# A change to a kernel

A Trainium2 kernel in Tile. Each change is traced through the code before it is run; then its result is given, and at the end why.

## The inputs

From the reference program:

~~~python
D_MODEL = 1024
BATCH = 1
SEQ = 256
DEPTH = 2
CHUNK = 64
EPS = 1e-6
ROPE_BASE = 10000.0
RET_HEADS = 4
RET_DIM = 128
RET_VDIM = 128
ATT_HEADS = 8
ATT_DIM = 64
ATT_LEFT_CHUNKS = 8
REL_CLIP = 128
REL_SIZE = CHUNK - 1 + REL_CLIP + 1
SB_HEADS = 16
SB_DIM = 64
SB_BLOCK = 128
N_EXPERTS = 16
N_GROUPS = 4
TOP_K = 2
D_EXPERT = 512
N_EVEN = (DEPTH + 1) // 2
N_ODD = DEPTH // 2
RET_W = RET_HEADS * RET_DIM
RET_VW = RET_HEADS * RET_VDIM
ATT_W = ATT_HEADS * ATT_DIM
EVEN_IN = 2 * RET_W + 2 * RET_VW + 3 * ATT_W
EVEN_MIX = RET_VW + ATT_W
EVEN_SPLITS = (RET_W, 2 * RET_W, 2 * RET_W + RET_VW, 2 * RET_W + 2 * RET_VW,
               2 * RET_W + 2 * RET_VW + ATT_W, 2 * RET_W + 2 * RET_VW + 2 * ATT_W)
SB_W = SB_HEADS * SB_DIM
ODD_IN = 3 * SB_W
HEAD_DIM = 64
ROPE_DIM = HEAD_DIM // 4
ROPE_THETA = 500000.0
Q_BLOCK = 128
FOX_HEADS = D_MODEL // (2 * HEAD_DIM)
NSA_HEADS = D_MODEL // (2 * HEAD_DIM)
NSA_KV_GROUPS = 2
NSA_HPG = NSA_HEADS // NSA_KV_GROUPS
def setup_inputs(seed=0):
    out = dict(first_inputs(seed))
    for name, value in second_inputs(seed + 1).items():
        if name != "x":
            out[name + "_2"] = value
    return out
def setup_inputs(seed=0):
    import zlib
    import numpy as np
    out = dict(_drawn_inputs(seed))
    spreads = {}
    factors = {'att_q_norm_g': 8.0,
     'att_k_norm_g': 3.837,
     'ev_cmp_pos_k_2': 29.431,
     'ev_cmp_pos_v_2': 4.089,
     'od_lambda_2': 8.0,
     'od_subln_g_2': 64.0,
     'att_rel_bias': 3.241}
    for name, (base, spread) in spreads.items():
        noise = np.random.default_rng([zlib.crc32(name.encode()), seed]).standard_normal(out[name].shape)
        drawn = base * np.exp(spread * noise) if base else spread * noise
        out[name] = __import__('jax').numpy.asarray(drawn.astype(out[name].dtype))
    for name, factor in factors.items():
        out[name] = (out[name] * factor).astype(out[name].dtype)
    return out
~~~

## The kernel

This version passes the check below. Parts that the changes do not touch are left out, as marked.

~~~python
import math
from collections import deque
from contextlib import ExitStack, contextmanager
import numpy as np
import concourse.bass as bass
import concourse.tile as tile
from concourse import mybir
from concourse._compat import with_exitstack
F32 = mybir.dt.float32
F32R = mybir.dt.float32r
BF16 = mybir.dt.bfloat16
I32 = mybir.dt.int32
# ... lines 13 to 17 left out
P = 128
D = 1024
S = 256
KD = 8
# ... lines 22 to 30 left out
_INS = [
    "x", "c", "ada_w", "ada_b", "norm1_g", "norm2_g", "even_w_in", "even_w_out", "att_q_norm_g",
    "att_k_norm_g", "att_rel_bias", "odd_w_in", "odd_w_out", "router_w", "router_b", "exp_w_gate",
    "exp_w_up", "exp_w_down", "mem_2", "positions_2", "sandwich_g_2", "mem_norm_g_2", "ev_w_in_2",
# ... lines 35 to 39 left out
def _pack(parts):
    offs, cols, n = {}, [], 0
    for name, a in parts:
# ... lines 43 to 46 left out
        cols.append(full)
        n += a.shape[1]
    return np.ascontiguousarray(np.concatenate(cols, axis=1)), offs
def shape_constants():
# ... lines 51 to 64 left out
        ("before", np.tile(np.concatenate([np.arange(4)[None, :] > np.arange(4)[:, None],
                                           np.arange(4)[None, :] < np.arange(4)[:, None]], axis=1).reshape(1, 32), (P, 1))),
# ... lines 67 to 69 left out
        ("slots", np.tile(np.arange(1, 257), (P, 1))),
# ... lines 71 to 73 left out
    masks, _ = _pack([
# ... lines 75 to 78 left out
    t = np.arange(S)
# ... lines 80 to 91 left out
    hot = (np.arange(192)[:, None] == idx[None, :]).astype(np.float32)
    first, fo = _pack([
# ... lines 94 to 98 left out
    return {"keep": keep, "masks": masks, "first": first, "hot": np.ascontiguousarray(hot)}, ko, fo
class Net:
    def __init__(self, ctx, tc, I, C, ko, fo):
        self.tc, self.nc, self.I, self.C = tc, tc.nc, I, C
# ... lines 103 to 105 left out
        self.gp = en(tc.tile_pool(name="gp", bufs=1))
        self.ring = en(tc.tile_pool(name="ring", bufs=RING))
        self.hl = en(tc.tile_pool(name="hl", bufs=HL))
        self.sp = en(tc.tile_pool(name="sp", bufs=2))
# ... lines 110 to 115 left out
        self.stream, self.split_units, self.raws, self.live = deque(), deque(), {}, 0
    @contextmanager
    def phase(self, name, ring=0, shared=False):
# ... lines 119 to 132 left out
    def bank(self, shape, name="bk", dt=F32):
        t = self.ps.tile([P, 512], dt, tag="bk", name=name)
        n = int(np.prod(shape[1:]))
        v = t[:, :n]
        if len(shape) == 3:
            v = v.rearrange("p (a b) -> p a b", a=shape[1])
        elif len(shape) == 4:
            v = v.rearrange("p (a b c) -> p a b c", a=shape[1], b=shape[2])
        return v[: shape[0]]
    def tr(self, out, in_):
        n = in_.shape[0]
        self.nc.tensor.transpose(out, in_, self.k("ident")[:n, :n])
    def copy(self, out, in_):
        self.flip ^= 1
        if self.flip:
            self.nc.scalar.copy(out, in_)
        else:
            self.nc.vector.tensor_copy(out, in_)
    def split(self, src, hi, lo):
        self.nc.scalar.copy(hi, src)
# ... lines 153 to 160 left out
    def wsplit(self, src):
# ... lines 162 to 164 left out
        pin(self.nc.scalar.copy(w[:, 0], src))
# ... lines 166 to 171 left out
    def plan_rows(self, W):
        nk, n = W.shape[0] // P, W.shape[1]
        kr, ku = self.cut_rows(nk, n)
        for k in range(0, nk, ku):
            k1 = k // kr * kr
            self.stream.append((W, (W.tensor.name, W.offset, k1), W[P * k1:P * (k1 + kr), :], (slice(None), slice(k - k1, k - k1 + ku))))
    def plan_cols(self, W):
        for b in range(W.shape[1] // P):
            c0 = 256 * (b // 2)
            self.stream.append((W, (W.tensor.name, W.offset, c0), W[:, c0:c0 + 256],
                                (slice(None), slice(None), slice(128 * (b % 2), 128 * (b % 2) + 128))))
    def plan_out(self, W, order=None):
        nk = W.shape[0] // P
        kr = min(nk, 4)
        for k1 in (order or range(0, nk, 2))[::kr // 2]:
            for c in range(2):
                for k0 in range(0, kr, 2):
                    self.stream.append((W, (W.tensor.name, W.offset, k1, c), W[P * k1:P * (k1 + kr), 512 * c:512 * c + 512],
                                        (slice(None), slice(k0, k0 + 2))))
    def plan_ffn(self, l):
        def raw(w, f):
# ... lines 193 to 195 left out
            sl = (slice(None), slice(b, b + 1)) if w == "ffn_wd_2" else \
                (slice(None), slice(None), slice(128 * b, 128 * b + 128))
            self.stream.append((W, (w, l, c0), src, sl))
# ... lines 199 to 204 left out
    def plan(self, on):
        I = self.I
# ... lines 207 to 210 left out
        if on("moe0"):
            self.stream.append(None)
# ... lines 213 to 219 left out
        if on("moe1"):
            self.stream.append(None)
# ... lines 222 to 245 left out
    def split_ahead(self, n):
        while len(self.split_units) < n and self.stream and self.stream[0] is not None \
# ... lines 248 to 251 left out
            self.split_units.append((W, self.wsplit(self.raws[key][sl])))
            self.live += 1
    def prefetch(self, n):
        for W, key, src, sl in list(self.stream)[:n]:
# ... lines 256 to 271 left out
        mm = self.nc.tensor.matmul
        mm(out, lh, rh, start=start, stop=False)
        mm(out, lh, rl, start=False, stop=False)
        mm(out, ll, rh, start=False, stop=stop)
    def run(self, *works):
        for w in works:
            for _ in w:
                self.tick()
    def later(self, n, f):
        self.late.append([n, f])
# ... lines 282 to 294 left out
    def along(self, work, rate=1.0):
        self.light.append([work, 0.0, rate])
# ... lines 297 to 326 left out
    def lin_rows(self, hT, W, evac):
# ... lines 328 to 331 left out
        for t in range(2):
            ps = self.bank([P, n], name="lin")
            for k0 in range(0, nk, ku):
                if t == 0:
                    units.append(self.unit(W))
                wh, wl = units[k0 // ku]
                for k in range(k0, k0 + ku):
                    sl = (slice(None), k, slice(128 * t, 128 * t + 128))
# ... lines 340 to 366 left out
    def hT_tiles(self):
        return (self.htp.tile([P, KD, S], F32R, tag="hThi", name="hThi"),
                self.htp.tile([P, KD, S], F32R, tag="hTlo", name="hTlo"))
# ... lines 370 to 377 left out
    def norm_turn(self, xn, tx, k0):
        ps = self.bank([P, 4, P], name="tr")
        for k in range(4):
            self.tr(ps[:, k, :], xn[:, tx, 128 * (k0 + k):128 * (k0 + k + 1)])
        return ps
    def norm_cols(self, ps, hT, t, k0, A, B=None):
# ... lines 384 to 397 left out
        cols = slice(128 * t, 128 * t + 128)
# ... lines 399 to 411 left out
    def rows_T(self, rows, oT, k0, n, t, scale=None):
# ... lines 413 to 416 left out
        for k in range(n):
            self.tr(ps[:, k, :], rows[:, 128 * k:128 * k + 128])
        sl = (slice(None), slice(k0, k0 + n), slice(128 * t, 128 * t + 128))
        if scale is None:
            nc.scalar.copy(hi[sl], ps)
# ... lines 422 to 427 left out
    def start(self):
        nc, I = self.nc, self.I
# ... lines 430 to 450 left out
        self.tr(pc, cc)
        nc.scalar.activation(self.cT[:, :, 0:1], pc.unsqueeze(2), AF.Silu)
    def biases(self):
        I = self.I
# ... lines 455 to 459 left out
    def turn_vec(self, v, c):
        ps = self.bank([P, P], name="vt")
        self.tr(ps, v)
        self.nc.vector.tensor_copy(c, ps)
    def vectors(self):
        nc, I = self.nc, self.I
# ... lines 466 to 491 left out
    def ada_start(self):
        self.modc, self.moda, self.gate = [], [], {}
        for l in range(2):
            self.modc.append(self.gp.tile([P, 6, 8], F32, name=f"modc{l}"))
            self.moda.append(self.gp.tile([P, 2, 8], F32, name=f"moda{l}"))
# ... lines 497 to 500 left out
    def ada(self, n):
        nc, I = self.nc, self.I
        for l, w, half in [self.ada_todo.popleft() for _ in range(n)]:
            c = 2 * w + half
            if w in (2, 5) and half == 0:
                self.gate[l, w] = self.sp.tile([P, D], F32, tag="gate", name="gate")
                self.tc.keep_in_program_order(
                    nc.gpsimd.dma_start(self.gate[l, w], I["ada_b"][l, D * w:D * w + D].partition_broadcast(P)))
            ps = self.bank([P, 512], name="ada")
            for r in range(2):
                raw = self.load(I["ada_w"][l][512 * r:512 * r + 512, 512 * c:512 * c + 512])
                for j in range(4):
                    nc.tensor.matmul(ps[32 * j:32 * j + 32, :], self.cT[:, 4 * r + j, :], raw[:, j, :],
                                     start=r == 0, stop=r == 1, tile_position=(0, 32 * j))
                yield
            row = self.sp.tile([P, 512], F32, tag="gt", name="adarow")
            self.copy(row, ps)
            self.later(2, lambda l=l, w=w, half=half, row=row: self.ada_out(l, w, half, row))
            yield
    def ada_out(self, l, w, half, row):
        nc = self.nc
        if w in (2, 5):
            g = self.gate[l, w][:, 512 * half:512 * half + 512]
# ... lines 524 to 530 left out
        h = slice(4 * half, 4 * half + 4)
# ... lines 532 to 538 left out
    def out_start(self, oT, W, ks, parts, order=None):
# ... lines 540 to 555 left out
    def out_part(self, t, c, k0):
# ... lines 557 to 561 left out
        for k in range(2):
            sl = (slice(None), k0 + k, slice(128 * t, 128 * t + 128))
# ... lines 564 to 575 left out
    def add_gated(self, gate):
        V = self.nc.vector
        def done(t, ps):
            for c in range(2):
                tmp = self.sp.tile([P, 512], F32, tag="e2", name="gt2")
                sl = slice(512 * c, 512 * c + 512)
                V.tensor_tensor(tmp, ps[c], gate[:, sl], op=ALU.mult)
                V.tensor_tensor(self.x[:, t, sl], self.x[:, t, sl], tmp, op=ALU.add)
        return done
    def post_norm(self, ps, t, gbc):
# ... lines 586 to 591 left out
        for c in range(2):
            tmp.append(self.sp.tile([P, 512], F32, tag="e2", name="gt2"))
# ... lines 594 to 598 left out
    def gain_rows(self, l, s):
        g = self.sp.tile([P, D], F32, tag="gate", name="gain")
# ... lines 601 to 608 left out
    def att_rows(self, ap, qT, kT, more=None, mask=None, scale=1.0, tag=""):
        nc = self.nc
        ps = self.bank([P, 384], name="sc")
        mm = nc.tensor.matmul
# ... lines 613 to 624 left out
        for t, sl in ((0, slice(0, 128)), (1, slice(128, 384))):
# ... lines 626 to 628 left out
    def p_T(self, ap, p, bufs=2):
        ps = self.bank([P, 384], name="pT")
        self.tr(ps[:, 0:128], p[:, 0:128])
        self.tr(ps[:, 128:256], p[:, 128:256])
        self.tr(ps[:, 256:384], p[:, 256:384])
        pT = ap.tile([P, 384], F32, tag="pT", name="pT", bufs=bufs)
        self.copy(pT, ps)
        return pT
    def av_rows(self, o, sl, pT, v, vs):
        mm = self.nc.tensor.matmul
# ... lines 639 to 641 left out
    def weights_rows(self, ap, qT, kT, more=None, mask=None, gate=None):
        V = self.nc.vector
        p, sm = self.att_rows(ap, qT, kT, more, mask)
        V.reciprocal(sm, sm)
        if gate is not None:
            V.tensor_tensor(sm, sm, gate, op=ALU.mult)
        for t, cs in ((0, slice(0, 128)), (1, slice(128, 384))):
            V.tensor_scalar(p[:, cs], p[:, cs], sm[:, t:t + 1], None, op0=ALU.mult)
        return p
    def both(self, o, pT, vs, first=True, last=True):
        for j, (oc, pc) in enumerate(((slice(0, 256), slice(0, 256)), (slice(128, 256), slice(256, 384)))):
            for b in range(2):
                self.nc.tensor.matmul(o[64 * b:64 * b + 64, oc], vs[b][:, j, :], pT[b][:, pc], start=first and j == 0,
                                      stop=last and j == 1, tile_position=(0, 64 * b))
    def finish(self, oT, o, k):
        self.nc.scalar.copy(oT[0][:, k, :], o)
        self.nc.vector.tensor_tensor(oT[1][:, k, :], o, oT[0][:, k, :].bitcast(F32), op=ALU.subtract)
    def rel_setup(self):
        nc, I = self.nc, self.I
        hot = self.sp.tile([96, 2, 384], F32, tag="xn", name="hot", bufs=1)
        self.dma(hot, self.C["hot"].rearrange("(a p) u -> p a u", p=96))
# ... lines 663 to 666 left out
        for a in range(2):
            self.tr(pt[:, a, :], rb[:, 96 * a:96 * a + 96])
# ... lines 669 to 671 left out
        for a in range(2):
            nc.tensor.matmul(pe, rbT[:, a, :], hot[:, a, :], start=a == 0, stop=a == 1)
# ... lines 674 to 677 left out
    def mixer0(self):
        nc, I = self.nc, self.I
        W = I["even_w_in"][0]
        fo = self.fo
        with self.phase("m0") as ap:
            oT = ap.tile([P, KD, S], F32R, name="oTh"), ap.tile([P, KD, S], F32R, name="oTl")
            ft = ap.tile([P, self.C["first"].shape[1]], F32, name="ft")
# ... lines 685 to 705 left out
            self.dma(ft, self.C["first"])
# ... lines 707 to 709 left out
            rqk = ap.tile([P, 2, 4, S], F32, tag="rqk", name="rqk")
# ... lines 711 to 716 left out
            def rotated(dst):
                def evac(t, ps):
# ... lines 719 to 728 left out
                    def turn():
                        pt = self.bank([P, 4, P], name="qT")
                        for h in range(4):
                            self.tr(pt[:, h, :], t1[:, h, :, :].rearrange("p a b -> p (a b)"))
                        self.copy(dst[:, :, 128 * t:128 * t + 128], pt)
                    self.later(4, turn)
                return evac
            def normed(i, g, scale):
                def evac(t, ps):
# ... lines 738 to 747 left out
                    if not att:
                        att["qk"] = self.sp.tile([P, 2, 4, S], F32, tag="xn", name="aqk", bufs=1)
                    def turn():
                        pt = self.bank([P, 4, P], name="aT")
                        for m in range(4):
                            self.tr(pt[:, m, :], qn[:, 2 * m:2 * m + 2, :].rearrange("p a b -> p (a b)"))
# ... lines 754 to 763 left out
            run(lin(hT, cols(2), lambda t, ps: self.copy(rv[:, t, :], ps)))
# ... lines 765 to 776 left out
            def ret_out(h):
                sl = slice(128 * h, 128 * h + 128)
# ... lines 779 to 799 left out
            values = lin(hT, cols(6), lambda t, ps: self.copy(av[:, t, :], ps))
# ... lines 801 to 810 left out
            def out(h):
# ... lines 812 to 814 left out
                o = self.bank([P, S], name="ao")
# ... lines 816 to 822 left out
            self.out_end(self.add_gated(self.gate[0, 2]))
    def moe(self, l):
        nc, I, tc = self.nc, self.I, self.tc
        V = nc.vector
        mm = nc.tensor.matmul
        A, B = self.scale_shift(l, 1)
        with self.phase(f"moe{l}", MOE_RING, True) as mp:
            self.table("sigmoid_and_others")
            rwh, rwl, rbias = self.rwh, self.rwl, self.rbias
            gate = self.gate[l, 5]
# ... lines 833 to 835 left out
            sc = mp.tile([P, 2, 16], F32, name="sc")
            xh = mp.tile([P, 2, D], F32R, name="xh")
            xl = mp.tile([P, 2, D], F32R, name="xl")
            pt = self.bank([P, 2, NE], name="rlT")
            for t in range(2):
                self.run(self.norm_tile(self.x, t, xn, t, hT, t, A, B))
                for c in range(2):
                    sl = (slice(None), t, slice(512 * c, 512 * c + 512))
                    nc.scalar.copy(xh[sl], xn[sl])
                    tc.keep_in_program_order(V.tensor_tensor(xl[sl], xn[sl], xh[sl].bitcast(F32), op=ALU.subtract))
                pl = self.bank([NE, P], name="rl")
                for k in range(KD):
                    ts = (slice(None), k, slice(128 * t, 128 * t + 128))
                    self.mm3(pl, (rwh[:, k, :], rwl[:, k, :]), (hi[ts], lo[ts]), k == 0, k == KD - 1)
                lg = mp.tile([NE, P], F32, tag="lg", name="lg", bufs=2)
                nc.scalar.copy(lg, pl)
                self.tr(pt[:, t, :], lg)
                nc.scalar.activation(sc[:, t, :], pt[:, t, :], AF.Sigmoid)
            sel = mp.tile([P, 2, 16], F32, name="sel")
            V.tensor_tensor(sel, sc, rbias.unsqueeze(1).to_broadcast([P, 2, 16]), op=ALU.add)
            def rank(val, n, nm):
                c = mp.tile([P, n, 4, 8], F32, name=nm + "c")
                own = val.unsqueeze(3).to_broadcast([P, n, 4, 4])
                other = val.unsqueeze(2).to_broadcast([P, n, 4, 4])
                V.tensor_tensor(c[:, :, :, 0:4], other, own, op=ALU.is_gt)
                V.tensor_tensor(c[:, :, :, 4:8], other, own, op=ALU.is_ge)
                m = self.k("before").rearrange("p (a b) -> p a b", a=4).unsqueeze(1).to_broadcast([P, n, 4, 8])
                V.tensor_tensor(c, c, m, op=ALU.mult)
                r = mp.tile([P, n, 4], F32, name=nm + "r")
                V.tensor_reduce(r, c, axis=AX.X, op=ALU.add)
                return r
            sel4 = sel.rearrange("p t (g e) -> p (t g) e", e=4)
            pair = mp.tile([P, 8, 6], F32, name="pair")
            V.tensor_tensor(pair[:, :, 0:3], sel4[:, :, 0:3], sel4[:, :, 1:4], op=ALU.add)
            V.tensor_tensor(pair[:, :, 3:5], sel4[:, :, 0:2], sel4[:, :, 2:4], op=ALU.add)
            V.tensor_tensor(pair[:, :, 5:6], sel4[:, :, 0:1], sel4[:, :, 3:4], op=ALU.add)
            gs = mp.tile([P, 2, 4], F32, name="gs")
            V.tensor_reduce(gs.rearrange("p t g -> p (t g)"), pair, axis=AX.X, op=ALU.max)
            re = rank(sel4, 8, "e")
            rg = rank(gs, 2, "g")
            V.tensor_scalar(re, re, 1.5, None, op0=ALU.is_lt)
            pick = mp.tile([P, 2, 16], BF16, name="pick")
            V.scalar_tensor_tensor(pick.rearrange("p t (g e) -> p (t g) e", e=4),
                                   rg.rearrange("p t g -> p (t g)").unsqueeze(2).to_broadcast([P, 8, 4]), 0.5, re,
                                   op0=ALU.is_lt, op1=ALU.mult)
            pr = self.bank([P, 2, 16], name="pr")
            ones = self.b16["ones"]
            mm(pr[:, 0, :], self.b16["lexc"], pick[:, 0, :], start=True, stop=True)
            mm(pr[:, 1, :], ones, pick[:, 0, :], start=True, stop=False)
            mm(pr[:, 1, :], self.b16["lexc"], pick[:, 1, :], start=False, stop=True)
            rk = mp.tile([P, 2, 16], F32, name="rk")
            V.scalar_tensor_tensor(rk, pr, 1.0, pick, op0=ALU.add, op1=ALU.mult)
            pc = self.bank([1, 16], name="pc")
            mm(pc, ones[:, 0:1], pick[:, 0, :], start=True, stop=False)
            mm(pc, ones[:, 0:1], pick[:, 1, :], start=False, stop=True)
            cnt = mp.tile([1, 8], F32, name="cnt")
            V.tensor_reduce(cnt, pc.rearrange("p (a b) -> p a b", b=2), axis=AX.X, op=ALU.max)
            cnti = mp.tile([1, 8], I32, name="cnti")
            V.tensor_copy(cnti, cnt)
            cs = mp.tile([P, 2, 16], F32, name="cs")
            V.tensor_tensor(cs, sc, pick, op=ALU.mult)
            den = mp.tile([P, 2], F32, name="den")
            V.tensor_reduce(den, cs, axis=AX.X, op=ALU.add)
            V.reciprocal(den, den)
            V.tensor_tensor(cs, cs, den.unsqueeze(2).to_broadcast([P, 2, 16]), op=ALU.mult)
            ch = mp.tile([P, 2, 16], F32R, name="ch")
            cl = mp.tile([P, 2, 16], F32R, name="cl")
            self.split(cs, ch, cl)
            def hot(ps, r):
                n = 2 * len(ps)
                oh = mp.tile([P, 2, n, 64], F32R, tag=f"oh{n}", name="oh")
                io = slots[:, 64 * r:64 * r + 64].unsqueeze(1).to_broadcast([P, n, 64])
                for t in range(2):
                    e = rk[:, t, 2 * ps[0]:2 * ps[0] + n].unsqueeze(2).to_broadcast([P, n, 64])
                    V.tensor_tensor(oh[:, t, :, :], e, io, op=ALU.is_equal)
                return oh.rearrange("p t e s -> p t (e s)")
            def gather(oh):
                n = oh.shape[2]
                if n == 256:
                    whole = self.sp.tile([P, KD, n], F32, tag="xn", name="hg", bufs=1)
                    hg = [whole[:, k, :] for k in range(KD)]
                else:
                    half = [self.sp.tile([P, 4, n], F32, tag="e1", name="hg") for _ in range(2)]
                    hg = [half[k // 4][:, k % 4, :] for k in range(KD)]
                per = 512 // n
                for b0 in range(0, KD, per):
                    ph = self.bank([P, per, n], name="ph")
                    for b in range(per):
                        for i, (t, xx) in enumerate(((0, xh), (0, xl), (1, xh), (1, xl))):
                            mm(ph[:, b, :], xx[:, t, 128 * (b0 + b):128 * (b0 + b) + 128], oh[:, t, :],
                               start=i == 0, stop=i == 3)
                    for b in range(per):
                        k = b0 + b
                        nc.scalar.activation(hg[k], ph[:, b, :], AF.Identity,
                                             scale=A[:, k:k + 1], bias=B[:, k:k + 1])
                return hg
            def up(p, r, W):
                if r or p % 2 == 0:
# ... lines 934 to 944 stand in the diff
                    for k in range(KD):
# ... lines 946 to 993 stand in the diff
                        V.tensor_tensor(self.x[:, t, cs], self.x[:, t, cs], py, op=ALU.add)
            engines = (mybir.EngineType.PE, mybir.EngineType.DVE, mybir.EngineType.Activation)
# ... lines 996 to 1021 stand in the diff
        V, Sc = nc.vector, nc.scalar
        mm = nc.tensor.matmul
        with self.phase("m1") as ap:
            oT = ap.tile([P, KD, S], F32R, name="oTh"), ap.tile([P, KD, S], F32R, name="oTl")
            self.table("natural_log_exp_and_others")
            hT = self.norm_T(self.x, *self.scale_shift(1, 0))
            part = {}
            def dense(g):
                qT = ap.tile([P, 2, S], F32, tag="qT", name="qT", bufs=2)
                kT = ap.tile([P, 2, S], F32, tag="kT", name="kT", bufs=2)
                v = ap.tile([P, 2, 256], F32, tag="v", name="v", bufs=2)
                part[g] = qT, kT, v
                yield from self.lin_rows(hT, W[:, 2048 + 256 * g:2304 + 256 * g], lambda t, ps: self.copy(v[:, t, :], ps))
                yield from self.lin_cols(hT, W[:, 256 * g:256 * g + 256],
                                         lambda b, ps: Sc.activation(qT[:, b, :], ps, AF.Copy, scale=0.125))
                yield from self.lin_cols(hT, W[:, 1024 + 256 * g:1280 + 256 * g], lambda b, ps: self.copy(kT[:, b, :], ps))
                yield from self.ada(2)
            st = {}
            def scores(i):
                if i % 4 == 0:
                    self.drain()
                    if i < 12:
                        self.todo.append(dense(i // 4 + 1))
                    else:
                        self.todo.append(self.out_start(oT, I["odd_w_out"][0], 6, [(0, 0), (0, 1), (1, 0)]))
                b, m = 64 * (i % 2), i % 4 // 2
                qT, kT, _ = part[i // 4]
                q, k = qT[b:b + 64, m, :], kT[b:b + 64, m, :]
                z = self.bank([P, 384], name="z")
                mm(z[:, 0:256], k[:, 0:128], q, start=True, stop=False)
                mm(z[:, 256:384], k[:, 128:256], q[:, 128:256], start=False, stop=False)
                self.add_mask(z, "stick")
                u = ap.tile([P, 384], F32, tag="u", name="u", bufs=4)
                V.tensor_scalar(u, z, 60.0, None, op0=ALU.min)
                Sc.activation(u, u, AF.Exp)
                Sc.activation(u, u, AF.Ln, bias=1.0)
                V.tensor_tensor(u, u, z, op=ALU.max)
                st[i] = z, u
            def sums(i):
                z, u = st[i]
                mm(z[:, 0:256], self.k("nuinc"), u[:, 0:256], start=False, stop=False, skip_group_check=True)
                mm(z[:, 128:256], self.k("nones"), u[:, 256:384], start=False, stop=False, skip_group_check=True)
                mm(z[:, 256:384], self.k("nuinc"), u[:, 256:384], start=False, stop=True, skip_group_check=True)
                a = ap.tile([P, 384], F32, tag="a", name="a", bufs=3)
                Sc.activation(a, z, AF.Exp)
                st[i] = a
            def out(i):
                b, a = 64 * (i % 2), st[i]
                if i % 2 == 0:
                    st["o"] = self.bank([P, 256], name="so")
                o, v = st["o"], part[i // 4][2]
                vs = slice(64 * (i % 4), 64 * (i % 4) + 64)
                mm(o[b:b + 64, :], v[:, 0, vs], a[:, 0:256], start=True, stop=False, tile_position=(0, b))
                mm(o[b:b + 64, 128:256], v[:, 1, vs], a[:, 256:384], start=False, stop=True, tile_position=(0, b))
                if i % 2:
                    Sc.copy(oT[0][:, i // 2, :], o)
                    V.tensor_tensor(oT[1][:, i // 2, :], o, oT[0][:, i // 2, :].bitcast(F32), op=ALU.subtract)
                    self.ready = i // 2 + 1
            self.run(dense(0))
            self.flush()
            self.pipe(16, (scores, sums, out), 1)
            self.drain()
            self.out_end(self.add_gated(self.gate[1, 2]))
    def rope_setup(self):
        nc = self.nc
        V = nc.vector
        with self.tc.tile_pool(name="rp", bufs=1) as rp:
            pi = rp.tile([P, 2], I32, name="pi")
            nc.scalar.dma_start(pi, self.I["positions_2"].rearrange("o (t p) -> p (o t)", p=P))
            pf = rp.tile([P, 2], F32, name="pf")
            V.tensor_copy(pf, pi)
            ang = rp.tile([P, 2, 8], F32, name="ang")
            V.tensor_tensor(ang, pf.unsqueeze(2).to_broadcast([P, 2, 8]),
                            self.k("inv2").unsqueeze(1).to_broadcast([P, 2, 8]), op=ALU.mult)
            two_pi = 2.0 * math.pi
            c1 = 6.28125
            c2 = math.floor((two_pi - c1) * 2 ** 17) / 2 ** 17
            c3 = math.floor((two_pi - c1 - c2) * 2 ** 26) / 2 ** 26
            c4 = two_pi - c1 - c2 - c3
            magic = 1.5 * 2 ** 23
            lim = 3.1415925
            self.trig = []
            for nm, ph in (("cos2", 0.25), ("sin2", 0.0)):
# ... lines 1105 to 1117 left out
                self.trig.append(o)
    def rope_rows(self, view, t, nh):
        V, G = self.nc.vector, self.nc.gpsimd
# ... lines 1121 to 1129 left out
    def mixer2(self):
        nc, I = self.nc, self.I
        V, Sc, G = nc.vector, nc.scalar, nc.gpsimd
        mm = nc.tensor.matmul
        W = I["ev_w_in_2"][0]
        with self.phase("m2") as ap:
# ... lines 1136 to 1145 left out
            nqT = ap.tile([P, 4, S], F32, name="nqT")
            kT2 = ap.tile([P, 2, S], F32, name="kT2")
# ... lines 1148 to 1151 left out
            fall = ap.tile([72, S], F32R, name="fall")
# ... lines 1153 to 1155 left out
            def rows(c0, n, more=None):
                def evac(t, ps):
                    self.copy(R[:, t, c0 - 1536:c0 - 1536 + n], ps)
# ... lines 1159 to 1161 left out
            def dense(g):
                c0 = 256 * g
                if not fx:
                    fx["qk"] = self.sp.tile([P, 2, 4, S], F32, tag="xn", name="fqk", bufs=1)
                    fx["v"] = self.sp.tile([P, 2, 512], F32, tag="gate", name="fv")
# ... lines 1167 to 1169 left out
                yield from self.lin_cols(hT, W[:, 512 + c0:768 + c0], lambda b, ps: self.copy(k[:, 2 * g + b, :], ps))
                yield from self.lin_rows(hT, W[:, 1024 + c0:1280 + c0],
                                         lambda t, ps: self.copy(fx["v"][:, t, c0:c0 + 256], ps))
            def turn_k(t, br):
                pk = self.bank([P, P], name="nkT")
                self.tr(pk, R[:, t, (776, 1032)[br]:(904, 1160)[br]])
                self.copy(kT2[:, br, 128 * t:128 * t + 128], pk)
            def prepared(t):
# ... lines 1178 to 1183 left out
                def turn():
                    pt = self.bank([P, 4, P], name="nqT")
                    for m in range(4):
                        self.tr(pt[:, m, :], qs[:, m, :, :].rearrange("p a b -> p (a b)"))
# ... lines 1188 to 1197 left out
            def forget():
# ... lines 1199 to 1208 left out
                pg = self.bank([72, S], name="fall")
# ... lines 1210 to 1215 left out
            def compressed():
# ... lines 1217 to 1221 left out
                for i in range(2):
                    self.tr(pp[:, i, :], pos[:, i, :])
                V.tensor_copy(posT, pp)
                for i, (nm, c0) in enumerate((("k", 520), ("v", 648))):
                    px = self.bank([P, 2, 2, 64], name="cx")
                    for g in range(2):
                        for t in range(2):
                            for r in range(2):
                                mm(px[64 * r:64 * r + 64, g, t, :], R[:, t, c0 + 64 * g:c0 + 64 * g + 64], even[:, r, :],
                                   start=True, stop=True, tile_position=(0, 64 * r))
# ... lines 1232 to 1244 left out
                for nm in "kv":
                    pc = self.bank([P, P], name="ch")
                    for r in range(4):
                        for j in range(4):
                            m = 4 * r + j
                            mm(pc[32 * j:32 * j + 32, :], Y[nm][:, m, :, :].rearrange("p g c -> p (g c)"), w1[nm][:, m, :],
                               start=r == 0, stop=r == 3, tile_position=(0, 32 * j))
                    part.append(self.sp.tile([P, P], F32, tag="e2", name="cpart"))
                    self.copy(part[-1], pc)
# ... lines 1254 to 1271 left out
                for g in range(2):
                    mm(pq[64 * g:64 * g + 64, :], w2["k"], gh[:, 0, g, :], start=True, stop=True, tile_position=(0, 64 * g))
# ... lines 1274 to 1283 left out
                cs = ap.tile([P, 2, 8, 16], F32, name="cs")
                cm = ap.tile([P, 2, 8], F32, name="cm")
                cr = ap.tile([P, 2, 8], F32, name="cr")
                pcs = self.bank([P, 2, 2, 64], name="cs")
# ... lines 1288 to 1290 left out
                V.tensor_tensor(cs, pcs.rearrange("p t g (m c) -> p t (g m) c", c=16),
                                cmpm.unsqueeze(2).to_broadcast([P, 2, 8, 16]), op=ALU.add)
                V.tensor_reduce(cm, cs, axis=AX.X, op=ALU.max)
                V.tensor_scalar(cm, cm, -1.0e29, None, op0=ALU.max)
                V.tensor_tensor(cs, cs, cm.unsqueeze(3).to_broadcast([P, 2, 8, 16]), op=ALU.subtract)
                Sc.activation(cs, cs, AF.Exp)
                V.tensor_reduce(cr, cs, axis=AX.X, op=ALU.add)
# ... lines 1298 to 1300 left out
                V.tensor_tensor(cs, cs, cr.unsqueeze(3).to_broadcast([P, 2, 8, 16]), op=ALU.mult)
                yield
                yield
                pt = self.bank([P, S], name="csT")
                for t in range(2):
                    self.tr(pt[:, 128 * t:128 * t + 128], cs[:, t].rearrange("p h c -> p (h c)"))
                cT = ap.tile([P, S], F32, name="csT")
                self.copy(cT, pt)
# ... lines 1309 to 1315 left out
            def nscores(i):
                h, br = 2 * (i // 4) + i % 2, i // 2 % 2
                g, m = h // 4, h % 4
                at[i] = self.weights_rows(ap, nqT[64 * g:64 * g + 64, m, :], kT2[64 * g:64 * g + 64, br, :],
                                          gate=gl3[:, :, h, 1 + br])
            def nout(i):
# ... lines 1322 to 1324 left out
                if br == 0:
                    cz["o"] = self.bank([P, S], name="no")
                c0 = (904, 1160)[br] + 64 * (p // 2)
                self.both(cz["o"], at[i - 1:i + 1], [R[:, :, c0:c0 + 64]] * 2, br == 0, False)
                if br:
                    while "p" not in cz:
                        self.fill(1)
                    for b in range(2):
                        mm(cz["o"][64 * b:64 * b + 64, :], cz["v"][:, 2 * p + b, :], cz["p"], start=False, stop=True,
                           tile_position=(0, 64 * b))
                    done(cz["o"], 4 + p)
            def scores(h):
                if h == 0:
                    self.need(first)
# ... lines 1339 to 1346 left out
            def out(h):
                if h % 2 == 0:
                    return
                o = self.bank([P, S], name="fo")
# ... lines 1351 to 1358 left out
            first, second = dense(0), dense(1)
            oT = ap.tile([P, KD, S], F32R, name="oTh"), ap.tile([P, KD, S], F32R, name="oTl")
            self.ready = 0
            self.todo.extend([first, second,
# ... lines 1363 to 1367 left out
    def mixer3(self):
        nc, I = self.nc, self.I
        V, Sc, G = nc.vector, nc.scalar, nc.gpsimd
        mm = nc.tensor.matmul
        W = I["od_w_in_2"][0]
        lam_init = 0.8 - 0.6 * math.exp(-0.3 * 1)
        with self.phase("m3") as ap:
# ... lines 1375 to 1389 left out
            def dense(g):
                qT = ap.tile([P, 2, S], F32, tag="qT", name="qT", bufs=2)
                kT = ap.tile([P, 2, S], F32, tag="kT", name="kT", bufs=2)
                v = ap.tile([P, 2, 256], F32, tag="v", name="v", bufs=2)
                part[g] = qT, kT, v
                def rotated(dst, sc):
                    def evac(t, ps):
# ... lines 1397 to 1399 left out
                        def turn():
                            pt = self.bank([P, 2, P], name="dT")
                            for m in range(2):
                                self.tr(pt[:, m, :], rows[:, 128 * m:128 * m + 128])
                            self.copy(dst[:, :, 128 * t:128 * t + 128], pt)
# ... lines 1405 to 1408 left out
                yield from self.lin_rows(hT, W[:, 2048 + 256 * g:2304 + 256 * g], lambda t, ps: self.copy(v[:, t, :], ps))
            st = {}
            def scores(h):
                if h % 2 == 0:
                    self.drain()
                    if h < 6:
                        self.todo.append(dense(h // 2 + 1))
                    else:
                        self.todo.append(self.out_start(oT, I["od_w_out_2"][0], 6, [(0, 0), (0, 1), (1, 0)]))
                qT, kT, _ = part[h // 2]
                st[h] = []
                for br in range(2):
# ... lines 1421 to 1425 left out
                    st[h].append((p, sm))
                    self.fill(1)
                (p1, r1), (p2, r2) = st[h]
                for t, cs in ((0, slice(0, 128)), (1, slice(128, 384))):
                    V.tensor_scalar(p1[:, cs], p1[:, cs], r1[:, t:t + 1], None, op0=ALU.mult)
                    V.scalar_tensor_tensor(p1[:, cs], p2[:, cs], r2[:, t:t + 1], p1[:, cs], op0=ALU.mult, op1=ALU.add)
            def turned(h):
                st[h] = self.p_T(ap, st[h][0][0])
            def out(h):
# ... lines 1435 to 1437 left out
                hs = slice(128 * (h % 2), 128 * (h % 2) + 128)
# ... lines 1439 to 1453 left out
            oT = ap.tile([P, KD, S], F32R, name="oTh"), ap.tile([P, KD, S], F32R, name="oTl")
# ... lines 1455 to 1458 left out
    def cross(self, l):
        nc, I = self.nc, self.I
        V, Sc = nc.vector, nc.scalar
        mm = nc.tensor.matmul
        with self.phase(f"ca{l}") as ap:
            memt = self.sp.tile([P, 2, D], F32, tag="xn", name="memt", bufs=1)
            mT = ap.tile([P, KD, S], F32R, name="mTh"), ap.tile([P, KD, S], F32R, name="mTl")
            kT = ap.tile([P, 2, S], F32, name="kT")
            v = ap.tile([P, 2, 256], F32, name="v")
            qT = ap.tile([P, 2, S], F32, name="qT")
# ... lines 1469 to 1471 left out
            self.run(self.lin_cols(mT, I["ca_wk_2"][l], lambda b, ps: self.copy(kT[:, b, :], ps)))
            hT = self.norm_T(self.x, self.sand(l, 2))
            oT = ap.tile([P, 2, S], F32R, name="oTh"), ap.tile([P, 2, S], F32R, name="oTl")
# ... lines 1475 to 1479 left out
            values = self.lin_rows(mT, I["ca_wv_2"][l], lambda t, ps: self.copy(v[:, t, :], ps))
            self.todo.extend([values, self.out_start(oT, I["ca_wo_2"][l], 0, [])])
            def scores(h):
                b, m = 64 * (h % 2), h // 2
                ps = self.bank([P, 2, 256], name="cs")
# ... lines 1485 to 1494 left out
            def turned(h):
                pt = self.bank([P, 2, 2, P], name="cpT")
                for t in range(2):
                    for j in range(2):
                        self.tr(pt[:, t, j, :], st[h][:, t, 128 * j:128 * j + 128])
                st[h] = ap.tile([P, 2, 2, P], F32, tag="pT", name="pT", bufs=3)
                self.copy(st[h], pt)
            def out(h):
                self.need(values)
                sl = slice(64 * h, 64 * h + 64)
# ... lines 1505 to 1516 left out
    def ffn(self, l):
        nc, I = self.nc, self.I
        V, Sc = nc.vector, nc.scalar
        mm = nc.tensor.matmul
        with self.phase(f"ff{l}", 2) as ap:
# ... lines 1522 to 1526 left out
            def up(f):
                pp = self.bank([P, 2, 256], name="pgu")
                for i, W in enumerate((wg, wu)):
                    wh, wl = self.unit(W)
                    for k in range(KD):
                        self.mm3(pp[:, i, :], (wh[:, k, :], wl[:, k, :]), (hi[:, k, :], lo[:, k, :]), k == 0, k == KD - 1)
                    self.free()
                g = ap.tile([P, 256], F32, tag="g", name="g", bufs=2)
                Sc.activation(g, pp[:, 0, :], AF.Silu)
                V.tensor_tensor(g, g, pp[:, 1, :], op=ALU.mult)
                gh = ap.tile([P, 256], F32R, tag="gh", name="gh", bufs=5)
                gl = ap.tile([P, 256], F32R, tag="gl", name="gl", bufs=5)
                self.split(g, gh, gl)
                act[f] = gh, gl
            def down(f, t):
                if t == 0:
                    act[f] += self.unit(wd)
                gh, gl, wh, wl = act[f]
                ts = slice(128 * t, 128 * t + 128)
                for c in range(2):
                    cs = slice(512 * c, 512 * c + 512)
                    self.mm3(y[t][c], (gh[:, ts], gl[:, ts]), (wh[:, 0, cs], wl[:, 0, cs]), f == 0, f == nf - 1)
                if t:
                    self.free()
            late = nf - 3
            for f in range(nf + 1):
                if f < nf:
                    up(f)
                if f:
                    down(f - 1, 0)
                    if f - 1 < late:
                        down(f - 1, 1)
            self.post_norm(y[0], 0, gbc)
            for f in range(late, nf):
                down(f, 1)
            self.post_norm(y[1], 1, gbc)
@with_exitstack
def tile_net(ctx, tc, I, C, ko, fo, out, stages=None):
    nc = tc.nc
    net = Net(ctx, tc, I, C, ko, fo)
    on = lambda s: stages is None or s in stages
# ... lines 1568 to 1606 left out
    arrays, I = {}, {}
# ... lines 1608 to 1610 left out
        I[name] = nc.dram_tensor(f"in_{name}", a.shape, mybir.dt.from_np(a.dtype), kind="ExternalInput").ap()
# ... lines 1612 to 1621 left out
~~~

## The check

Each version is built for the chip and then run in the instruction-level simulator with its race detector on. The run must end, and the outputs must be finite and agree with the reference within bounds. A version can fail by a data race, a semaphore race, a deadlock, NaN or inf, wrong values, a read of memory that it has not written, or a refusal by the build. The simulator fills memory that was never written with NaN and refuses most reads of bytes that still belong to an earlier tile. Tile gives a tile its slot at its first write; tiles of one tag take their slots in the order in which the code first writes them, while other ready work may be reordered; a deadlock over slots is found when the kernel is built.

## Change 1, to the kernel above

~~~diff
--- before.py
+++ after.py
@@ -934,11 +934,10 @@
                     oh = hot((p,) if r else (p, p + 1), r)
                     hg = gather(oh)
                     if r == 0:
-                        self.hg = hg
-                    q = slice(0, 128)
-                else:
-                    q = slice(128, 256)
-                hg = hg if r else self.hg
+                        self.first = oh, hg
+                if r == 0:
+                    oh, hg = self.first
+                q = slice(128, 256) if r == 0 and p % 2 else slice(0, 128)
                 pg = self.bank([P, 512], name="pg")
                 pu = self.bank([P, 512], name="pu")
                 for w, pp in ((W[0], pg), (W[1], pu)):
@@ -946,48 +945,44 @@
                         for j in range(2):
                             mm(pp[64 * j:64 * j + 64, :], hg[k][:, q][:, 64 * j:64 * j + 64], w[j][k // 4][:, k % 4, :],
                                start=k == 0, stop=k == KD - 1, tile_position=(0, 64 * j))
+                pS = self.bank([P, 256], name="pS")
+                pw = self.bank([P, 16], name="pw")
+                for t in range(2):
+                    self.tr(pS[:, 128 * t:128 * t + 128], oh[:, t, q].bitcast(F32))
+                    mm(pw, oh[:, t, q], ch[:, t, :], start=t == 0, stop=False)
+                    mm(pw, oh[:, t, q], cl[:, t, :], start=False, stop=t == 1)
                 hd = self.htp.tile([P, 2, 512], F32, tag="hTlo", name="hd")
                 nc.scalar.activation(hd[:, 0, :], pg, AF.Silu)
                 V.tensor_tensor(hd[:, 1, :], hd[:, 0, :], pu, op=ALU.mult)
+                Sm = mp.tile([P, 256], F32R, tag="Sm", name="Sm", bufs=2)
+                nc.scalar.copy(Sm, pS)
+                ws = mp.tile([P, 1], F32, tag="ws", name="ws", bufs=2)
+                nc.scalar.copy(ws[0:64, :], pw[0:64, 2 * p:2 * p + 1])
+                nc.scalar.copy(ws[64:128, :], pw[64:128, 2 * p + 1:2 * p + 2])
                 pt = self.bank([P, 4, P], name="hT")
                 for k in range(4):
                     self.tr(pt[:, k, :], hd[:, 1, 128 * k:128 * k + 128])
-                if r in (1, 2):
+                if r:
                     hidT = self.sp.tile([P, 4, P], F32, tag="e2", name="hidT")
                 else:
-                    hidT = mp.tile([P, 4, P], F32, tag=f"hidT{r}", name="hidT", bufs=1 if r else 2)
+                    hidT = mp.tile([P, 4, P], F32, tag="hidT", name="hidT", bufs=2)
                 V.tensor_copy(hidT, pt)
-                return hidT
-            def down(p, r, W, hidT):
-                oh = hot((p,), r)
-                pS = self.bank([P, 256], name="pS")
-                for t in range(2):
-                    self.tr(pS[:, 128 * t:128 * t + 128], oh[:, t, :].bitcast(F32))
-                Sm = mp.tile([P, 256], F32R, tag="Sm", name="Sm", bufs=2)
-                V.tensor_copy(Sm, pS)
-                pw = self.bank([P, 16], name="pw")
-                for t in range(2):
-                    mm(pw, oh[:, t, :], ch[:, t, :], start=t == 0, stop=False)
-                    mm(pw, oh[:, t, :], cl[:, t, :], start=False, stop=t == 1)
-                ws = mp.tile([P, 1], F32, tag="ws", name="ws", bufs=2)
-                V.tensor_copy(ws[0:64, :], pw[0:64, 2 * p:2 * p + 1])
-                V.tensor_copy(ws[64:128, :], pw[64:128, 2 * p + 1:2 * p + 2])
+                return hidT, Sm, ws
+            def down(W, hidT, Sm, ws):
                 eo = self.htp.tile([P, 4, 512], F32R, tag="hThi", name="eo")
-                po = [self.bank([P, 512], name="po") for _ in range(2)]
-                for k in range(4):
-                    for c in range(2):
-                        for j in range(2):
-                            mm(po[c][64 * j:64 * j + 64, :], hidT[:, k, 64 * j:64 * j + 64],
-                               W[2][j][k // 2][:, k % 2, 512 * c:512 * c + 512], start=k == 0, stop=k == 3,
-                               tile_position=(0, 64 * j))
                 for c in range(2):
                     cs = slice(512 * c, 512 * c + 512)
+                    po = self.bank([P, 512], name="po")
+                    for k in range(4):
+                        for j in range(2):
+                            mm(po[64 * j:64 * j + 64, :], hidT[:, k, 64 * j:64 * j + 64],
+                               W[2][j][k // 2][:, k % 2, cs], start=k == 0, stop=k == 3, tile_position=(0, 64 * j))
                     of = self.sp.tile([P, 512], F32, tag="gt", name="of")
-                    V.scalar_tensor_tensor(of, po[c], ws, gate[:, cs], op0=ALU.mult, op1=ALU.mult)
+                    V.scalar_tensor_tensor(of, po, ws, gate[:, cs], op0=ALU.mult, op1=ALU.mult)
                     self.split(of, eo[:, c, :], eo[:, 2 + c, :])
-                for t in range(2):
-                    for c in range(2):
-                        cs = slice(512 * c, 512 * c + 512)
+                for c in range(2):
+                    cs = slice(512 * c, 512 * c + 512)
+                    for t in range(2):
                         py = self.bank([P, 512], name="py")
                         mm(py, Sm[:, 128 * t:128 * t + 128], eo[:, c, :], start=True, stop=False)
                         mm(py, Sm[:, 128 * t:128 * t + 128], eo[:, 2 + c, :], start=False, stop=True)
@@ -996,26 +991,19 @@
             def weights(src, step, p):
                 return [[self.load(w[k0:k0 + step, :]) for k0 in range(0, w.shape[0], step)]
                         for w in (I[src][l, 2 * p], I[src][l, 2 * p + 1])]
-            def up_again(p, r):
+            def again(p, r):
                 if r < 4:
-                    with tc.If(count[p] > 64 * r):
-                        hid[p].append(up(p, r, W[p]))
-                        up_again(p, r + 1)
-            def down_again(p, r):
-                if r < 4:
-                    with tc.If(count[p] > 64 * r):
-                        down(p, r, W[p], hid[p][r])
-                        down_again(p, r + 1)
-            W, hid, count = {}, {}, {}
+                    with tc.If(count > 64 * r):
+                        down(W, *up(p, r, W))
+                        again(p, r + 1)
             for p in range(8):
-                W[p] = [weights("exp_w_gate", 512, p), weights("exp_w_up", 512, p), weights("exp_w_down", 256, p)]
-                count[p] = nc.values_load(cnti[0:1, p:p + 1], engines=engines, min_val=0, max_val=S)
-                hid[p] = [up(p, 0, W[p])]
-                up_again(p, 1)
+                W = [weights("exp_w_gate", 512, p), weights("exp_w_up", 512, p), weights("exp_w_down", 256, p)]
+                count = nc.values_load(cnti[0:1, p:p + 1], engines=engines, min_val=0, max_val=S)
+                own = up(p, 0, W)
+                again(p, 1)
                 if p == 7:
                     self.resume()
-                down(p, 0, W[p], hid[p][0])
-                down_again(p, 1)
+                down(W, *own)
     def mixer1(self):
         nc, I = self.nc, self.I
         W = I["odd_w_in"][0]
~~~

### Trace

1. The diff, hunk by hunk.
- `up`, head: the pair `oh, hg` is kept as `self.first` instead of `self.hg`, and `q` is one expression.
- `up`, middle: `pS` and `pw` (two `bk` banks) are filled here from `oh[:, t, q]`. `Sm` and `ws` (mp, bufs=2 each) are written by ScalarE instead of VectorE.
- `hidT`: every `r` > 0 uses sp tag `e2`; `r` = 0 uses mp tag `hidT`, bufs=2.
- `down`: takes `W, hidT, Sm, ws`; one `po` per `c` replaces two at once; the final loops are swapped.
- Driver: `again` runs `up` then `down` inside each nested `If`, and the `r` = 0 `down` comes last. `W` and `count` are plain names.

2. Indices of `oh`. For p=0, r=0, `hot((0,1),0)` has n=4 and a flattened last dimension of 256, in blocks of 64 for experts 0, 1, 2, 3. `q` is 0:128, experts 0 and 1. For p=1, r=0 no new tile is made; `oh, hg = self.first` gives the same tiles and `q` is 128:256, experts 2 and 3. For p=1, r=1 the first branch runs with n=2, last dimension 128, and `q` is 0:128 because `r == 0` is false. p=6 and p=7 repeat the even and odd cases, `rk` columns 12:16. The old `down` built `hot((p,), 0)` with the same comparisons, so the selected values are identical. `ws` reads column 2p for rows 0:64 and 2p+1 for rows 64:128, matching those blocks.

3. Does the `oh` of p=0 survive until p=1? Its tag is `oh4`. Between the two uses, `again(0, 1)` calls `hot((p,), r)`, which uses `oh2`. The next `oh4` first write is at p=2, after the last read of p=1 in program order. Its partner `hg` in sp tag `xn`, bufs=1, has the same span as before; for `r` > 0, n is 128 and `gather` takes the two `e1` tiles. No other `oh4` or `xn` writer is printed inside the loop, though the body of `resume` is left out.

4. `Sm` and `ws` slots. At p=0, `own` writes Sm#0 and ws#0 and holds them until the last `down`. With count above 64, r=1 writes Sm#1 in the second slot; its `down` reads it before `again(p, 2)` is called. r=2 then needs a slot while Sm#0 is alive. Would it wait for Sm#0, whose reader is behind the enclosing `If`? Under strict rotation that would be a cycle. Tile instead allocates from a pool of free slots, with a release depending on all accessors of a tile, so r=2 takes the slot freed by r=1; r=3 likewise. `up(1, 0)` takes that free slot, and `again(1, 1)` takes the one freed by `down(W, *own)` of p=0. At most two are live at once.

5. `hidT`. `own` sits in tag `hidT`, so it is not in competition with the `e2` tiles of r=1, 2, 3. Each `e2` tile is consumed by its `down` before the next `up`. Formerly two `e2` tiles lived across conditionals; now one does. The size is 4*128*4 = 2048 bytes, that of the `[P, 512]` users of the tag. The old `hidT3` tag goes away, so space shrinks.

6. PSUM. `up`, after any `gather` with its `ph` banks, first writes `pg`, `pu`, `pS`, `pw`, `pt`, `pg` and `pu` being released by the Silu and the multiply, `pS` and `pw` by the ScalarE copies. Every later need is for one bank at a time. `ps` bufs are left out, but the passing `cross`, `att` and `ffn` code holds several banks too, with `ffn` printing four long-lived `y[t][c]` banks plus `pp`. No bank is held by `own` across the conditional. The unseen bank count remains a small uncertainty.

7. Accumulation flags. `pw`: the first matmul has start at t=0, three follow, stop at the last; the transposes between go to `pS`, a different bank. The Trainium skill page on PSUM says a start clears only its bank and quadrants. In `po`, j=0 covers partitions 0:64 and j=1 covers 64:128, so the k=0 starts touch different quadrants. Each `po` now has one c, k from 0 to 3. Row tiles do not differ, since the position is (0, 64j).

8. Operands of the moved copies. `nc.scalar.copy(Sm, pS)` reads PSUM fp32 and writes an F32R SBUF tile; `nc.scalar.copy(xh[sl], xn[sl])` is the same output kind, so the rounding needed by the F32R matmul is produced. The values are 0 and 1, exact in any case. `ws` is fp32 to fp32, with starts at partitions 0 and 64 on both sides. ScalarE can read PSUM. The new scalar copies run inside `If`, and `engines` includes Activation, so its register holds `count`. `of` has one PSUM tensor input, `po`; `ws` and `gate` are in SBUF.

9. Ordering on ScalarE: `copy(Sm)` follows the Silu. The reader is the `py` matmul on PE; `ws` is read by VectorE. Both are cross-engine edges that Tile tracks per tile, including WAR at slot reuse. No hand-written wait went with the removed block.

10. Weight ring. p=0 loads 2 experts * (2 gate + 2 up + 2 down) = 12 tiles. Formerly the conditional `up_again` needed the 8 gate and up tiles, and the down tiles were first needed after it. Now the r=1 conditional contains both, so with `again(p, 2)` still reading gate and up inside it, all 12 must be resident at once. Could the ring be smaller than 12? A down load would then wait for a gate release behind the conditional that needs the down tile, which is a deadlock at build. Each tile is 8 KiB, 12 of them 96 KiB. `MOE_RING` and the body of `phase` are left out, so this cannot be settled. The phase takes a special ring size for this layer, and the loads of one pair are issued as one group, which suits a ring of at least 12; that is plausible, not shown.

11. `resume()` at p=7. It was called with 4 down tiles still to be read by `down(p, 0)`, and it is now called in the same state: gate and up finished, `own` waiting. The demand after it is no greater.

12. `htp`. `hd` (`hTlo`) lives only inside `up`, `eo` (`hThi`) only inside `down`. `own` keeps neither across the conditional, so even one slot each serves. `of` in `gt` is read by `split` before the next but one.

13. `down` loops: `cs` is set in the outer `c` loop and read in the inner `t` loop at `self.x[:, t, cs]`; all four (t, c) pairs occur once. `py` uses `Sm` columns of t and `eo` c and 2+c, as before. The sum into `x` now takes rounds r ≥ 1 before r=0, an fp32 rounding difference only.

14. Names. `again` reads `W` and `count` of `moe` at call time, immediately after both are assigned for this p; `up` and `down` take `W` as a parameter. The tuple `hidT, Sm, ws` matches `down(W, hidT, Sm, ws)`. `self.first` has no other printed user.

15. Weighing. Values, flags and lifetimes agree. The riskiest new access is the read of `Sm` and `ws` by `down(W, *own)` after the nested conditionals used the same tags; `bufs=2`, with `down` directly inside each `again`, closes it. What is left is a slot deadlock if the ring holds fewer than 12 tiles, which no printed line shows. The forecast is a pass, with deadlock as the main alternative.

Verdict before the run: it passes the check (chance of passing: 80 in 100).

### Result

The version deadlocked.

~~~text
DeadlockException: Deadlock detected!
Tile w_2423 (needed by I-2424, InstDMACopy from kernel.py::159) is waiting for a slot of tag 'w' (without tag= or offset=, a tile's tag is its name) of pool 'ring' (bufs=4); all of that tag's slots are held by w_1791, w_1793, w_1795, w_1797.
Tile w_2431 (needed by I-2432, InstDMACopy from kernel.py::159) is waiting for a slot of tag 'w' (without tag= or offset=, a tile's tag is its name) of pool 'moe0_ring' (bufs=3); all of that tag's slots are held by w_1799, w_1801, w_1803.
Tile w_2437 (needed by I-2438, InstDMACopy from kernel.py::159) is waiting for a slot of tag 'w' (without tag= or offset=, a tile's tag is its name) of pool 'hl' (bufs=7); all of that tag's slots are held by w_1805, w_1807, w_1809, w_1811, w_1813, w_2419, w_2421.
Tile oh_3035 (needed by I-3036, InstTensorTensor from kernel.py::910) is waiting for a slot of tag 'oh4' of pool 'moe0' (bufs=1); all of that tag's slots are held by oh_1827.
Tile Sm_2025 (needed by I-1932, BassTileConditionalBlock from kernel.py::996) is waiting for a slot of tag 'Sm' (without tag= or offset=, a tile's tag is its name) of pool 'moe0' (bufs=2); only 1 of that tag's slots is held (by Sm_1920), but this control-flow block can't start until as many are free as its body uses.
If the tiles on a line above must be live at the same time, raise bufs= for their tag or give some of them another tag.
  line 1606, in kernel: with tile.TileContext(nc, schedule_with_timeline_sim=True) as tc:
~~~

## Trying a fix

The message's decisive line is `Sm_2025`: tag `Sm` of pool `moe0` has bufs=2, `Sm_1920` holds one slot, and the `BassTileConditionalBlock` may not start until as many are free as its body uses. `own = up(p, 0, W)` writes `Sm_1920`, whose readers stand in `down(W, *own)`, after `again(p, 1)`. The nested body writes `Sm` for r=1, 2, 3, so it evidently wants both slots before entry; its rounds cannot take turns in one slot beside the outer tile as step 4 supposed. Moving `Sm` and `ws` into `up` set this off. `ws` has the same shape. The `w` lines show all 12 tiles of p=0 resident in 4+3+7 slots, so the ring only queues behind this. A repair must separate the r=0 tiles from the conditional rounds' tags, as `hidT` already does.

~~~diff
--- before.py
+++ after.py
@@ -955,7 +955,7 @@
                 nc.scalar.activation(hd[:, 0, :], pg, AF.Silu)
                 V.tensor_tensor(hd[:, 1, :], hd[:, 0, :], pu, op=ALU.mult)
-                Sm = mp.tile([P, 256], F32R, tag="Sm", name="Sm", bufs=2)
+                Sm = mp.tile([P, 256], F32R, tag=f"Sm{min(r, 1)}", name="Sm", bufs=1 if r else 2)
                 nc.scalar.copy(Sm, pS)
-                ws = mp.tile([P, 1], F32, tag="ws", name="ws", bufs=2)
+                ws = mp.tile([P, 1], F32, tag=f"ws{min(r, 1)}", name="ws", bufs=1 if r else 2)
                 nc.scalar.copy(ws[0:64, :], pw[0:64, 2 * p:2 * p + 1])
                 nc.scalar.copy(ws[64:128, :], pw[64:128, 2 * p + 1:2 * p + 2])
~~~

Nothing of `own` alive across the conditional then shares a tag with its body, so `own` cannot withhold a slot. Rounds r=1, 2, 3 reuse one slot in turn, as `oh2` did in the passing kernel. One more `Sm` slot costs 1024 bytes per partition, and `ws` little, against 2048 saved with `hidT3`. The main risk is a hidden second deadlock over banks or the weight ring around `resume`, whose body is left out. Chance of passing: 85 in 100.

The patched version passed the check.

The pass confirms that separating the tags of `r` = 0 from those of later rounds cures the deadlock for the check; the patched version was not run on a chip. `Sm` and `ws` were split together, so the `ws` hunk is not proven alone. `ws` resembles `Sm` in where it is written and read, not in its tile shape. The word "must" in the try is too strong: the message also offers a higher `bufs=` for the tag. The patch gives up the second slot that rounds 1 to 3 had, and costs a third slot for each of the two names. The rest of the change stands, and no other printed line needs the same mending.

## Why change 1 failed

The deciding rule is in the message: a control-flow block cannot start "until as many are free as its body uses". The block is placed as one unit, so a tile whose last reader can only run behind it cannot give up its slot in time.

Before the change `Sm` and `ws` were written and read within one `down`. `down(p, 0, ...)` was over before `down_again(p, 1)` claimed the slots, which is what protected these lines.

On a chip. The build stops while the instructions are being ordered, so no program exists and nothing reaches a chip.

The trace in hindsight. Step 4 went wrong. It asked the right question and closed it with "Tile instead allocates from a pool of free slots", "so r=2 takes the slot freed by r=1". That assumes that a tile outside the conditional may keep its slot while the rounds inside share the other. The block's demand for `Sm` slots has to be free at its start. The printed code showed the danger: `Sm` with `bufs=2`, one tile live from `own` to the final `down`, and three more of that tag inside `again(p, 1)`.

Step 5 noted that `hidT` of `own` has its own tag, but did not ask why `Sm` lacked one. Its remark that one `e2` tile still lives across conditionals is false: each is read before the nested `If`. Step 15 repeated step 4's closure.

Step 10's alternative was a deadlock over weight tiles. The 14 slots hold the 12 it counted, and the patched version leaves that demand unchanged.

To carry over. When a tile is moved so that it stays live across a conditional block, check whether it shares its tag with the block's body. If it does, and the body does not itself use that tile, the slots left over must cover all the slots that the body uses, nested rounds included, not merely the tiles live at one moment. The patched body, whose tag no outer tile shares, runs its three rounds through one `Sm` slot.
